# A change to a kernel

A Trainium2 kernel in Tile. Each change is traced through the code before it is run; then its result is given, and at the end why.

## The inputs

From the reference program:

~~~python
D_MODEL = 1024
BATCH = 1
SEQ = 1024
DEPTH = 1
CTX_LEN = 256
GRID_W = 64
D_CONV = 1024
CONV_W = 3
N_Q_HEADS = 8
N_KV_HEADS = 2
HEAD_DIM = 128
GROUP = N_Q_HEADS // N_KV_HEADS
ROPE_THETA = 10000.0
D_FF = 2816
Q_BLOCK = 128
EPS = 1e-6
N_MOD = 9
Q_W = N_Q_HEADS * HEAD_DIM
KV_W = N_KV_HEADS * HEAD_DIM
PIECE_WIDTHS = (D_CONV, D_CONV, D_CONV, Q_W, KV_W, KV_W, 2 * D_MODEL)
D_IN = int(sum(PIECE_WIDTHS))
SPLITS = tuple(int(s) for s in np.cumsum(PIECE_WIDTHS)[:-1])
kernel_name = "hybrid_shortconv_gqa_macaron_dit_layer"
_drawn_inputs = setup_inputs
def setup_inputs(seed: int = 0) -> dict:
    key = jax.random.key(seed)
    ks = jax.random.split(key, 24)
    def nrm(k, shape, scale):
        return jax.random.normal(k, shape, jnp.float32) * scale
    def gain(k, shape):
        return 1.0 + 0.1 * jax.random.normal(k, shape, jnp.float32)
    L = DEPTH
    return {
        "x": nrm(ks[0], (BATCH, SEQ, D_MODEL), 1.0),
        "c": nrm(ks[1], (BATCH, D_MODEL), 1.0),
        "ctx": nrm(ks[2], (BATCH, CTX_LEN, D_MODEL), 1.0),
        "c_ctx": nrm(ks[3], (D_MODEL,), 1.0),
        "w_mod": nrm(ks[4], (L, D_MODEL, N_MOD * D_MODEL), 0.5 * D_MODEL ** -0.5),
        "b_mod": nrm(ks[5], (L, N_MOD * D_MODEL), 0.02),
        "norm1_g": gain(ks[6], (L, D_MODEL)),
        "norm2_g": gain(ks[7], (L, D_MODEL)),
        "norm3_g": gain(ks[8], (L, D_MODEL)),
        "ffn1_w_in": nrm(ks[9], (L, D_MODEL, 2 * D_FF), D_MODEL ** -0.5),
        "ffn1_w_out": nrm(ks[10], (L, D_FF, D_MODEL), D_FF ** -0.5),
        "w_in": nrm(ks[11], (L, D_MODEL, D_IN), D_MODEL ** -0.5),
        "conv_w": nrm(ks[12], (L, CONV_W, D_CONV), CONV_W ** -0.5),
        "q_norm_g": gain(ks[13], (L, HEAD_DIM)),
        "k_norm_g": gain(ks[14], (L, HEAD_DIM)),
        "w_branch_conv": nrm(ks[15], (L, D_CONV, D_MODEL), D_CONV ** -0.5),
        "w_branch_attn": nrm(ks[16], (L, Q_W, D_MODEL), Q_W ** -0.5),
        "w_out": nrm(ks[17], (L, D_MODEL, D_MODEL), D_MODEL ** -0.5),
        "ffn2_w_in": nrm(ks[18], (L, D_MODEL, 2 * D_FF), D_MODEL ** -0.5),
        "ffn2_w_out": nrm(ks[19], (L, D_FF, D_MODEL), D_FF ** -0.5),
        "final_g": gain(ks[20], (D_MODEL,)),
    }
def setup_inputs(seed=0):
    import zlib
    import numpy as np
    out = dict(_drawn_inputs(seed))
    spreads = {}
    factors = {'ctx': 8.0,
     'c_ctx': 5.192,
     'b_mod': 2.722,
     'norm1_g': 3.453,
     'norm3_g': 4.015,
     'q_norm_g': 8.0,
     'k_norm_g': 8.0}
    for name, (base, spread) in spreads.items():
        noise = np.random.default_rng([zlib.crc32(name.encode()), seed]).standard_normal(out[name].shape)
        drawn = base * np.exp(spread * noise) if base else spread * noise
        out[name] = __import__('jax').numpy.asarray(drawn.astype(out[name].dtype))
    for name, factor in factors.items():
        out[name] = (out[name] * factor).astype(out[name].dtype)
    return out
~~~

## The kernel

This version passes the check below. Parts that the changes do not touch are left out, as marked.

~~~python
import math
from contextlib import ExitStack
import concourse.bass as bass
import concourse.tile as tile
from concourse import mybir
from concourse._compat import with_exitstack
from concourse.masks import make_identity
F32 = mybir.dt.float32
F32R = mybir.dt.float32r
I32 = mybir.dt.int32
AF = mybir.ActivationFunctionType
ALU = mybir.AluOpType
AX = mybir.AxisListType
PSUM = bass.MemoryType.PSUM
DRAM = bass.MemoryType.DRAM
P = 128
D = 1024
KD = D // P
L = 1024
CT = 256
FF = 2816
NH = FF // P
HD = 128
# ... lines 24 to 28 left out
O_BG, O_CG, O_VC, O_Q, O_K, O_V, O_GC, O_GA = 0, 1024, 2048, 3072, 4096, 4352, 4608, 5632
C0, C1, CC = ("l", 0, 512), ("l", 512, 512), ("c", 0, CT)
A_BUFS = 38
W_BUFS = 4
AHEAD = 2
SLOT = 1024
# ... lines 35 to 61 left out
):
    nc = tc.nc
    act, dve, pool, pe, sp = nc.scalar, nc.vector, nc.gpsimd, nc.tensor, nc.sync
    const = ctx.enter_context(tc.tile_pool(name="const", bufs=1))
    apool = ctx.enter_context(tc.tile_pool(name="apool", bufs=A_BUFS))
    wpool = ctx.enter_context(tc.tile_pool(name="wpool", bufs=5))
# ... lines 68 to 70 left out
    dram = ctx.enter_context(tc.tile_pool(name="dram", bufs=1, space=DRAM))
    n_tiles = [0]
    def uniq(s):
        n_tiles[0] += 1
        return f"{s}_{n_tiles[0]}"
    def atile(name, shape=(P, SLOT), dt=F32):
        return apool.tile(list(shape), dt, tag="A", name=uniq(name))
    def ttile(name, n=512, dt=F32):
        t = tpool.tile([P, 512], dt, tag="t", name=uniq(name))
        return t[:, :n]
    def small(name, n, dt=F32):
        return spool.tile([P, n], dt, tag=f"s{n}_{name}", name=uniq(name))
    def ps_s(n=512):
        return psum.tile([P, 512], F32, tag="s", name=uniq("ps"), bufs=5)[:, :n]
    def ps_t(n=512):
        return psum.tile([P, 512], F32, tag="t", name=uniq("pt"), bufs=2)[:, :n]
    def ps_o(n=512):
        return psum.tile([P, 512], F32, tag="o", name=uniq("po"), bufs=1)[:, :n]
    strict = [False]
    def matmul(out, w, x, start, stop, pinned=False):
        inst = pe.matmul(out, w, x, start=start, stop=stop)
        if pinned or strict[0]:
            tc.keep_in_program_order(inst)
    def load(out, in_):
        inst = sp.dma_start(out=out, in_=in_)
        if strict[0]:
            tc.keep_in_program_order(inst)
    def transpose(out, in_, pinned=False):
        n = in_.shape[0]
        inst = pe.transpose(out, in_, ident[:n, :n])
        if pinned or strict[0]:
            tc.keep_in_program_order(inst)
    ident = const.tile([P, P], F32, name="ident")
    make_identity(nc, ident[:])
    ones = const.tile([P, 1], F32, name="ones")
    dve.memset(ones[:], 1.0)
    ones_r = const.tile([P, 1], F32R, name="ones_r")
    act.copy(out=ones_r[:], in_=ones[:])
# ... lines 109 to 111 left out
    def load_vectors(group, rows):
        raw = ttile("vraw", P)
# ... lines 114 to 121 left out
        dst = bcol[:] if group == "b" else cols[:, n_vec[0] : n_vec[0] + r0]
# ... lines 123 to 130 left out
    modl = const.tile([P, 72], F32, name="modl")
    modc = const.tile([P, 40], F32, name="modc")
    def split(src, hi, lo, lo_eng=None, hi_eng=None):
        if hi_eng is dve:
            dve.tensor_copy(out=hi, in_=src)
        else:
            act.copy(out=hi, in_=src)
        (lo_eng or dve).tensor_sub(out=lo, in0=src, in1=hi.bitcast(F32))
    def load_w(src, shape, lo_eng=None):
        raw = wpool.tile([P, SLOT], F32, tag="raw", name=uniq("raw"), bufs=3)
# ... lines 141 to 169 stand in the diff
        dve.tensor_scalar(
            out=y[:].bitcast(I32), in0=a.bitcast(I32), scalar1=-0.5, scalar2=1597463007.0,
            op0=ALU.mult, op1=ALU.add,
        )
        for _ in range(3):
            dve.scalar_tensor_tensor(out=t[:], in0=y[:], scalar=-0.5, in1=y[:], op0=ALU.mult, op1=ALU.mult)
            dve.tensor_mul(out=t[:], in0=t[:], in1=a)
            dve.scalar_tensor_tensor(out=y[:], in0=t[:], scalar=1.5, in1=y[:], op0=ALU.add, op1=ALU.mult)
        return y
    def rstd_cols(accs, n, dim):
        nt = n // P
        pss = ps_t(nt)
        for j in range(nt):
            for i, acc in enumerate(accs):
                matmul(
                    pss[:, j : j + 1], acc[:, j * P : (j + 1) * P], ones[:], start=(i == 0),
                    stop=(i == len(accs) - 1), pinned=True,
                )
        a = small("rs_a", nt)
        dve.tensor_scalar(out=a[:], in0=pss, scalar1=dim * EPS, scalar2=None, op0=ALU.add)
        return rsqrt_cols(a[:], nt)
    def bcast(y, n):
        pr = ps_t(n)
# ... lines 193 to 217 stand in the diff
                        )
                yield
            parts = []
            for acc in accs:
# ... lines 222 to 228 stand in the diff
                matmul(pm[:1], ones_r[:], ah, start=True, stop=False, pinned=True)
                matmul(pm[:1], ones_r[:], al, start=False, stop=True, pinned=True)
                row = ttile("mrow")
                act.copy(out=row[:1], in_=pm[:1])
                mcol = small("mcol", 4)
                for j in range(4):
                    sp.dma_start(out=mcol[:, j : j + 1], in_=row[:1, j * P : (j + 1) * P])
                c0 = m * 8 + half * 4
                dve.tensor_add(out=mod[:, c0 : c0 + 4], in0=mcol[:], in1=bcol[:, c0 : c0 + 4])
            yield
    def fetch_mod(m, half):
        raws = []
        for kk in range(KD // 2):
            raw = atile("rawm", (P, 2, 512))
            o = m * D + half * 512
            load(out=raw[:], in_=w_mod[0, kk * 256 : (kk + 1) * 256, o : o + 512].rearrange("(a p) n -> p a n", p=P))
            raws.append(raw)
        return raws
    def first_mod(m, half, raws):
        sc = silu_c[:].rearrange("p (v k) -> p k v", k=KD)
        pr = ps_s()
# ... lines 250 to 252 left out
        act.copy(out=row[:2], in_=pr[:2])
# ... lines 254 to 258 left out
        for v, mod in enumerate((modl, modc)):
            dve.tensor_add(out=mod[:, c0 : c0 + 4], in0=pv2[:, v], in1=bcol[:, c0 : c0 + 4])
    def norm_gain(name, m, gname):
        g = {}
        for s, mod in (("l", modl), ("c", modc)):
            if s == "c" and m >= 5:
                continue
            t = const.tile([P, 8], F32, name=f"{name}_{s}")
            dve.tensor_scalar(
                out=t[:], in0=mod[:, (m + 1) * 8 : (m + 2) * 8], scalar1=1.0, scalar2=math.sqrt(D),
                op0=ALU.add, op1=ALU.mult,
            )
            o = voff[gname]
            dve.tensor_mul(out=t[:], in0=t[:], in1=cols[:, o : o + 8])
            g[s] = t
        return g
    def half_gate(name, m):
        g = {}
        for s, mod in (("l", modl), ("c", modc)):
            if s == "c" and m >= 5:
                continue
            t = const.tile([P, 8], F32, name=f"{name}_{s}")
# ... lines 281 to 295 stand in the diff
        for k in range(KD):
            sq = (acc, acc2)[k] if k < 2 else ttile("sq", n)
            act.activation(out=sq, in_=xs(k, ch), func=AF.Square)
            if k >= 2:
                a, eng = ((acc, dve), (acc2, pool))[k % 2]
                eng.tensor_add(out=a, in0=a, in1=sq)
        dve.tensor_add(out=acc, in0=acc, in1=acc2)
        return acc
    def modulated_norm(xs, hh, hl, ch, gain, mod, m):
        s, o, n = ch
        acc = sum_squares(xs, ch)
        yield
        y = rstd_cols([acc], n, D)
        yield
        pr = bcast(y, n)
        for k in range(KD):
            if k == KD // 2:
                yield
            t = ttile("nt", n)
            dve.tensor_mul(out=t, in0=xs(k, ch), in1=pr)
            dve.tensor_scalar(
                out=t, in0=t, scalar1=gain[s][:, k : k + 1], scalar2=mod[s][:, m * 8 + k : m * 8 + k + 1],
                op0=ALU.mult, op1=ALU.add,
            )
            split(t, hh(k, ch), hl(k, ch), dve if k % 3 == 0 else pool)
        yield
    mods = {"l": modl, "c": modc}
    def run(steps, n=None):
        if n is None:
            for _ in steps:
                pass
# ... lines 327 to 406 stand in the diff
            self.r[i][k] = t
        def modulated(self, out, k, ch, pr):
            dve.tensor_mul(out=out, in0=self.xs(k, ch), in1=pr)
            act.activation(
# ... lines 411 to 433 stand in the diff
            sq = self.acc[0] if d == 0 else ttile("sq")
            act.activation(out=sq, in_=self.xs(d, C1), func=AF.Square)
            if d == KD - 1:
                self.acc.append(sq)
            elif d:
                dve.tensor_add(out=self.acc[0], in0=self.acc[0], in1=sq)
        def norm1(self):
            y = rstd_cols(self.acc, 512, D)
            yield
            pr = bcast(y, 512)
            yield
            for k in range(4):
                f = self.h0[k]
                t22 = ttile("h22")
                if self.plain:
                    self.r[0][k] = atile("h12", (P, 2, 512))
                    t12 = self.r[0][k][:, 0]
                else:
                    t12 = ttile("h12")
                self.modulated(t12, k, C1, pr)
                self.modulated(t22, k + 4, C1, pr)
                self.keep(3, k, t22)
                t1, t2 = ttile("nt"), ttile("nt")
                t3 = ttile("nt")
                pool.tensor_sub(out=t1, in0=t12, in1=f[:, 0])
                dve.tensor_sub(out=t3, in0=t22, in1=t12)
                self.keep(7, k, t3)
                dve.tensor_sub(out=t2, in0=t22, in1=t1)
                self.keep(5, k, t1, pool)
                self.keep(6, k, t2)
                dve.tensor_sub(out=t2, in0=t2, in1=f[:, 1])
                self.keep(4, k, t2, pool)
                yield
        def part_second(self, k):
            t = self.r[0][k]
            h = atile("r0", (P, 2, 512), F32R)
            split(t[:, 0], h[:, 0], h[:, 1])
            self.r[0][k] = h
# ... lines 472 to 519 stand in the diff
            act.copy(out=u, in_=self.product(1))
# ... lines 521 to 528 stand in the diff
                run(norm, 1)
# ... lines 530 to 541 stand in the diff
            p5 = self.product(5)
            dve.tensor_add(out=v, in0=v, in1=p5)
            dve.tensor_add(out=u, in0=u, in1=p5)
            dve.tensor_add(out=u, in0=u, in1=self.product(3))
            return u, v
        def ffn(self, w_o, gate, last_chunks, after):
            def hidden(a, b, j, ch):
                if j % 2 == 0:
                    t = atile("hid", (P, 2, 512), F32R)
                    g = t[:, 0], t[:, 1]
                else:
                    g = ttile("gh", dt=F32R), ttile("gl", dt=F32R)
                act.activation(out=a, in_=a, func=AF.Silu)
                dve.tensor_mul(out=a, in0=a, in1=b)
# ... lines 556 to 562 stand in the diff
                for j in js:
                    u, c = self.next_first()
# ... lines 565 to 577 stand in the diff
                    s, o, n = ch
                    full = (C0, C1)[o // 512]
                    a = o - full[1]
                    for dt in range(KD):
                        po = ps_s(n)
                        c = (dt % 4) * P
                        terms = []
                        for j in (2 * pr, 2 * pr + 1):
                            wt = ws[j, dt // 4]
                            gh, gl = hid[j, full]
                            terms.append((wt[:, 0, c : c + P], wt[:, 1, c : c + P], gh[:, a : a + n], gl[:, a : a + n]))
                        mm3(po, terms)
                        dve.scalar_tensor_tensor(
                            out=xs(dt, ch), in0=po, scalar=gate[:, dt : dt + 1], in1=xs(dt, ch),
                            op0=ALU.mult, op1=ALU.add,
# ... lines 593 to 599 stand in the diff
        toks = []
        for j in range(n // P):
            t = atile("xtok")
            load(out=t[:], in_=src[o + j * P : o + (j + 1) * P, :])
# ... lines 604 to 615 stand in the diff
    load_vectors("b", [("b", b_mod[0])])
    first_mod(1, 0, fetch_mod(1, 0))
# ... lines 618 to 653 stand in the diff
            run(norm1, 1)
        elif t == 3:
            run(turnc)
            load_vectors(1, [
                ("g2", norm2_g[0]), ("g3", norm3_g[0]), ("gf", final_g), ("qg", q_norm_g[0]),
# ... lines 659 to 713 stand in the diff
        a1, b1 = mix.third(u, v)
        return (C0, a0, b0), (C1, a1, b1)
    def gate(dst, j, ch, g):
        act.activation(out=g, in_=g, func=AF.Sigmoid)
        sp.dma_start(out=dst[j, :, ch[1] : ch[1] + 512], in_=g)
    for i in range(KD):
        u = atile("u")
        for ch, cg, vc in mixed():
            dve.tensor_mul(out=u[:, ch[1] : ch[1] + 512], in0=cg, in1=vc)
        run(normc2, 1)
        for ch, bg, gc in mixed():
# ... lines 725 to 728 left out
            for j in (0, 2):
                a, b = max(o, 1 - j), min(o + 512, L + 1 - j)
                ya = y[:, a - o : b - o]
                dve.scalar_tensor_tensor(
                    out=ya, in0=u[:, a + j - 1 : b + j - 1], scalar=col(f"w{j}", i), in1=ya, op0=ALU.mult, op1=ALU.add
                )
            dve.tensor_mul(out=y, in0=y, in1=bg)
            sp.dma_start(out=yd[i, :, o : o + 512], in_=y)
        if i % 2:
            for ch, g0, g1 in mixed():
                gate(gad, i - 1, ch, g0)
                gate(gad, i, ch, g1)
# ... lines 741 to 749 stand in the diff
            for h in range(2)
        ]
    def proj_256(ps, w, ch, o):
        mm3(ps, [
            (h_hi(k, ch)[:, o : o + P], h_lo(k, ch)[:, o : o + P], w[k // 4][0][:, k % 4], w[k // 4][1][:, k % 4])
# ... lines 755 to 765 left out
        ch = CC if kt < 2 else C0 if kt < 6 else C1
# ... lines 767 to 772 left out
        sp.dma_start(out=rope_t[i][:], in_=rope[i])
# ... lines 774 to 778 left out
    def heads2(w, ch, g, dst):
# ... lines 780 to 782 left out
        for b in range(nt // 2):
            ps = ps_s()
# ... lines 785 to 820 left out
        for h in range(2):
            pt = ps_t(n)
            for j in range(nt):
                src = xt[j // 2][:, (j % 2) * 256 + h * HD : (j % 2) * 256 + (h + 1) * HD]
# ... lines 825 to 833 left out
        for ch in (C0, C1):
# ... lines 835 to 845 left out
    before = iter(())
# ... lines 847 to 850 left out
        before = h
# ... lines 852 to 854 left out
    for ch in (C0, C1):
# ... lines 856 to 862 left out
        for ch in (C0, C1):
# ... lines 864 to 878 left out
    class Unit:
        def __init__(self, hd, ch):
            self.hd, self.ch, self.g = hd, ch, hd // (NQ // NKV)
        def begin(self):
            o = self.ch[1]
            self.qs = wpool.tile([P, 2, 512], F32R, tag="wl", name=uniq("qs"), bufs=W_BUFS)
            split(q_f[self.hd][:, o : o + 512], self.qs[:, 0], self.qs[:, 1])
            self.pc = atile("pc", (P, 4, CT))
# ... lines 887 to 899 left out
                pl = wpool.tile([P, SLOT], F32, tag="raw", name=uniq("pl"), bufs=3)
# ... lines 901 to 913 left out
        def turn(self, kt):
            pt = ps_t()
            for qt in range(4):
                src = self.pc[:, qt, kt * P : (kt + 1) * P] if kt < 2 else self.pl[qt][:, (kt - 2) * P : (kt - 1) * P]
                transpose(pt[:, qt * P : (qt + 1) * P], src)
            pts = wpool.tile([P, 2, 512], F32R, tag="wh", name=uniq("pts"), bufs=W_BUFS)
            split(pt, pts[:, 0], pts[:, 1])
            return pts
        def values(self, kt, pts):
            if kt == 0:
                self.po = ps_o()
            po = self.po
# ... lines 926 to 929 left out
        def output(self):
# ... lines 931 to 934 left out
            pr = ps_t()
# ... lines 936 to 941 left out
        def second(self):
            turned = {}
            for kt in range(10 + AHEAD):
                if kt < 10:
                    turned[kt] = self.turn(kt)
                if kt >= AHEAD:
                    self.values(kt - AHEAD, turned.pop(kt - AHEAD))
                yield
            self.output()
# ... lines 951 to 953 left out
    def merge(j, ch):
# ... lines 955 to 958 left out
        sp.dma_start(out=ga, in_=gad[j, :, o : o + 512])
        sp.dma_start(out=z, in_=zd[j, :, o : o + 512])
        ps = ps_s()
# ... lines 962 to 973 left out
    for u in units[1:]:
        before = units[units.index(u) - 1].second()
# ... lines 976 to 979 left out
        run(before)
    before = units[-1].second()
    run(before, 4)
    merge(0, C0)
    run(before, 4)
    merge(1, C0)
    run(before)
    for j in range(KD):
# ... lines 988 to 1006 stand in the diff
            ])
            dve.scalar_tensor_tensor(
                out=xs(d, ch), in0=ps, scalar=modl[:, 40 + d : 41 + d], in1=xs(d, ch), op0=ALU.mult, op1=ALU.add
            )
            if ch == C1:
                fast.square(d)
# ... lines 1013 to 1020 left out
    def final(ch):
        s, o, n = ch
        acc = sum_squares(xs, ch)
# ... lines 1024 to 1030 left out
        for j in range(n // P):
            ot = atile("ot")
            for half in range(2):
                pt = ps_s()
# ... lines 1035 to 1042 left out
    last_chunks = (C0, ("l", 512, 256), ("l", 768, 256))
# ... lines 1044 to 1070 left out
def kernel(**inputs):
# ... lines 1072 to 1078 left out
    for name in _INS:
        a = _np.ascontiguousarray(inputs[name])
        arrays[f"in_{name}_dram"] = a
        args.append(nc.dram_tensor(f"in_{name}_dram", a.shape, _mybir.dt.from_np(a.dtype), kind="ExternalInput").ap())
    a = _rope_tables()
    arrays["in_rope_dram"] = a
    args.append(nc.dram_tensor("in_rope_dram", a.shape, _mybir.dt.from_np(a.dtype), kind="ExternalInput").ap())
    for i, (shape, dtype) in enumerate(_OUTS):
        dt = _mybir.dt.from_np(_np.dtype(dtype))
        args.append(nc.dram_tensor(f"out_{i}_dram", shape, dt, kind="ExternalOutput").ap())
# ... lines 1089 to 1093 left out
~~~

## The check

Each version is built for the chip and then run in the instruction-level simulator with its race detector on. The run must end, and the outputs must be finite and agree with the reference within bounds. A version can fail by a data race, a semaphore race, a deadlock, NaN or inf, wrong values, a read of memory that it has not written, or a refusal by the build. The simulator fills memory that was never written with NaN and refuses most reads of bytes that still belong to an earlier tile. Tile gives a tile its slot at its first write; tiles of one tag take their slots in the order in which the code first writes them, while other ready work may be reordered; a deadlock over slots is found when the kernel is built.

## Change 1, to the kernel above

~~~diff
--- before.py
+++ after.py
@@ -141,29 +141,19 @@
         hi = wpool.tile([P, SLOT], F32R, tag="wh", name=uniq("wh"), bufs=W_BUFS)
         lo = wpool.tile([P, SLOT], F32R, tag="wl", name=uniq("wl"), bufs=W_BUFS)
         a, b = shape
-        load(out=raw[:].rearrange("p (a b) -> p a b", a=a), in_=src)
-        split(raw[:], hi[:], lo[:], lo_eng)
-        v = lambda t: t[:].rearrange("p (a b) -> p a b", a=a)
+        n = a * b
+        v = lambda t: t[:, :n].rearrange("p (a b) -> p a b", a=a)
+        load(out=v(raw), in_=src)
+        split(raw[:, :n], hi[:, :n], lo[:, :n], lo_eng)
         return v(hi), v(lo)
     def load_cols(w, o, lo_eng=None):
         return load_w(w[:, o : o + P].rearrange("(k p) n -> p k n", p=P), (KD, P), lo_eng)
-    def load_rows(w, r, lo_eng=None):
-        return load_w(w[r : r + P, :].rearrange("p (k n) -> p k n", n=P), (KD, P), lo_eng)
     def mm3(ps, terms, k0=0, k1=None):
         last = len(terms) - 1
         for i, (wh, wl, xh, xl) in list(enumerate(terms))[k0:k1]:
             matmul(ps, wh, xh, start=(i == 0), stop=False)
             matmul(ps, wh, xl, start=False, stop=False)
             matmul(ps, wl, xh, start=False, stop=(i == last))
-    def mm3_together(groups, tick):
-        half = len(groups[0][1]) // 2
-        for k in range(half):
-            for ps, terms in groups:
-                mm3(ps, terms, k, k + 1)
-            tick()
-        for ps, terms in groups:
-            mm3(ps, terms, half)
-            tick()
     def rsqrt_cols(a, n):
         y = small("rs_y", n)
         t = small("rs_t", n)
@@ -193,25 +183,18 @@
         for j in range(n // P):
             transpose(pr[:, j * P : (j + 1) * P], y[:, j : j + 1].to_broadcast([P, P]), pinned=True)
         return pr
-    def later_mod(m, raws=None):
+    def later_mod(m):
         nv = 2 if m < 5 else 1
         for half in range(2):
             accs = [ttile(f"macc{v}") for v in range(nv)]
             o = m * D + half * 512
             for k in range(KD):
-                if raws is not None:
-                    raw = raws[half][k // 2][:, k % 2]
-                else:
-                    raw = ttile("rawm")
-                    load(out=raw, in_=w_mod[0, k * P : (k + 1) * P, o : o + 512])
+                raw = ttile("rawm")
+                load(out=raw, in_=w_mod[0, k * P : (k + 1) * P, o : o + 512])
                 for v in range(nv):
                     s = silu_c[:, v * 8 + k : v * 8 + k + 1]
                     if k == 0:
                         dve.tensor_scalar(out=accs[v], in0=raw, scalar1=s, scalar2=None, op0=ALU.mult)
-                    elif m == 2 and v == 1:
-                        t = ttile("mprod")
-                        act.activation(out=t, in_=raw, func=AF.Copy, scale=s)
-                        pool.tensor_add(out=accs[v], in0=accs[v], in1=t)
                     else:
                         dve.scalar_tensor_tensor(
                             out=accs[v], in0=raw, scalar=s, in1=accs[v], op0=ALU.mult, op1=ALU.add
@@ -222,7 +205,7 @@
                 ah, al = ttile("acch", dt=F32R), ttile("accl", dt=F32R)
                 split(acc, ah, al)
                 parts.append((ah, al))
-            for _ in range(3 if m == 2 else 6):
+            for _ in range(6):
                 yield
             for (ah, al), mod in zip(parts, (modl, modc)):
                 pm = ps_t()
@@ -281,15 +264,22 @@
             dve.tensor_scalar(out=t[:], in0=mod[:, m * 8 : (m + 1) * 8], scalar1=0.5, scalar2=None, op0=ALU.mult)
             g[s] = t
         return g
-    class Stream:
-        def __init__(self, name, dt, n_lat=KD, ctx_too=True):
-            self.lat = [atile(f"{name}l{k}", dt=dt) for k in range(n_lat)]
-            self.ctx = [atile(f"{name}c{k}", dt=dt) for k in range(2)] if ctx_too else None
+    class Latents:
+        def __init__(self, name):
+            self.name, self.t = name, {}
+        def pair(self, k, i):
+            if (k, i) not in self.t:
+                self.t[k, i] = atile(self.name, (P, 2, 512))
+            return self.t[k, i]
         def __call__(self, k, ch):
             s, o, n = ch
-            if s == "l":
-                return self.lat[k][:, o : o + n]
-            return self.ctx[k // 4][:, (k % 4) * CT : (k % 4 + 1) * CT]
+            a = o % 512
+            return self.pair(k % 4, o // 512)[:, k // 4, a : a + n]
+    class Context:
+        def __init__(self, name, dt=F32):
+            self.t = [atile(name, (P, 4, CT), dt) for _ in range(2)]
+        def __call__(self, k, ch=CC):
+            return self.t[k // 4][:, k % 4]
     def sum_squares(xs, ch):
         n = ch[2]
         acc, acc2 = ttile("sq_acc", n), ttile("sq_acc2", n)
@@ -327,80 +317,22 @@
         else:
             for _ in range(n):
                 next(steps, None)
-    def ffn(xs, hh, hl, w_i, w_o, gate, chunks, tick, last_chunks=None, after=lambda ch, d: None, ws0=None):
-        for pr in range(NH // 2):
-            js = (2 * pr, 2 * pr + 1)
-            hid, ws, slots = {}, {}, {}
-            def terms(j, i, ch):
-                wh, wl = ws[j][i]
-                return [(wh[:, k], wl[:, k], hh(k, ch), hl(k, ch)) for k in range(KD)]
-            def hidden(j, ch, pa, pb):
-                n = ch[2]
-                if n == CT:
-                    if "c" not in slots:
-                        slots["c"] = atile("hidc", (P, 4, CT), F32R)
-                    g = slots["c"][:, 2 * (j % 2) : 2 * (j % 2) + 2]
-                else:
-                    g = atile("hid", (P, 2, 512), F32R)[:]
-                hid[j, ch] = g
-                sa = ttile("sa", n)
-                act.activation(out=sa, in_=pa, func=AF.Silu)
-                dve.tensor_mul(out=sa, in0=sa, in1=pb)
-                split(sa, g[:, 0], g[:, 1])
-            def products(j, ch):
-                pa, pb = ps_s(ch[2]), ps_s(ch[2])
-                mm3(pa, terms(j, 0, ch))
-                tick(pr)
-                mm3(pb, terms(j, 1, ch))
-                hidden(j, ch, pa, pb)
-                tick(pr)
-            def weights(j):
-                ws[j] = load_cols(w_i, j * P), load_cols(w_i, FF + j * P)
-            if pr == 0:
-                ws.update(ws0 or {})
-                for j in js:
-                    if j not in ws:
-                        weights(j)
-                for ch in chunks:
-                    if ch == C0:
-                        pab = [ps_s() for _ in range(4)]
-                        mm3_together([(pab[i], terms(js[i // 2], i % 2, ch)) for i in range(4)], lambda: tick(0))
-                        for i, j in enumerate(js):
-                            hidden(j, ch, pab[2 * i], pab[2 * i + 1])
-                    else:
-                        for j in js:
-                            products(j, ch)
-            else:
-                for j in js:
-                    weights(j)
-                    for ch in chunks:
-                        products(j, ch)
-            wo = [load_rows(w_o, j * P) for j in js]
-            for ch in chunks if pr < NH // 2 - 1 or last_chunks is None else last_chunks:
-                s, o, n = ch
-                full = ch if s == "c" else (C0, C1)[o // 512]
-                a = o - full[1]
-                for d in range(KD):
-                    po = ps_s(n)
-                    mm3(po, [
-                        (
-                            wo[i][0][:, d], wo[i][1][:, d],
-                            hid[j, full][:, 0, a : a + n], hid[j, full][:, 1, a : a + n],
-                        )
-                        for i, j in enumerate(js)
-                    ])
-                    dve.scalar_tensor_tensor(
-                        out=xs(d, ch), in0=po, scalar=gate[s][:, d : d + 1], in1=xs(d, ch),
-                        op0=ALU.mult, op1=ALU.add,
-                    )
-                    if pr == NH // 2 - 1:
-                        after(ch, d)
+    def out_pieces(w, js):
+        ws = {}
+        for j in js:
+            t = wpool.tile([P, SLOT], F32, tag="raw", name=uniq("raw"), bufs=3)
+            load(t[:], w[j * P : (j + 1) * P, :])
+            for half in range(2):
+                wt = wpool.tile([P, 2, 512], F32R, tag="wh", name=uniq("wo"), bufs=W_BUFS)
+                split(t[:, half * 512 : (half + 1) * 512], wt[:, 0], wt[:, 1])
+                ws[j, half] = wt
+        return ws
     class Winograd:
-        FIRST = 3
-        def __init__(self, xs, gain, mod, m, pairs, plain=False):
+        def __init__(self, xs, gain, mod, m, pairs, plain=False, ahead=3, with_side=False):
             self.xs, self.gain, self.mod, self.m, self.plain = xs, gain, mod, m, plain
             self.r = {i: [None] * 4 for i in range(8)}
-            self.source, self.ahead = self.lefts(pairs), []
+            self.n_ahead, self.side, self.started, self.n_left = ahead, None, [], 0
+            self.source, self.ready = self.lefts(pairs, with_side), []
         def keep(self, i, k, src, lo_eng=None):
             t = atile(f"r{i}", (P, 2, 512), F32R)
             split(src, t[:, 0], t[:, 1], lo_eng)
@@ -411,23 +343,19 @@
                 out=out, in_=out, func=AF.Identity, scale=self.gain[:, k : k + 1],
                 bias=self.mod[:, self.m * 8 + k : self.m * 8 + k + 1],
             )
-        def norm0(self):
+        def norm0(self, in_place=False):
             acc = sum_squares(self.xs, C0)
             yield
             y = rstd_cols([acc], 512, D)
             yield
             pr = bcast(y, 512)
-            self.h0 = []
-            for k in range(4):
-                f = atile("h0", (P, 2, 512))
-                self.h0.append(f)
-                for i in range(2):
-                    self.modulated(f[:, i], k + 4 * i, C0, pr)
-                self.keep(1, k, f[:, 0])
-                self.keep(2, k, f[:, 1], pool)
-                if k == 1:
-                    yield
-            yield
+            self.h0 = [self.xs.pair(k, 0) if in_place else atile("h0", (P, 2, 512)) for k in range(4)]
+            for i in range(2):
+                for k in range(4):
+                    h = self.h0[k][:, i]
+                    self.modulated(h, k + 4 * i, C0, pr)
+                    self.keep(1 + i, k, h, pool if i else None)
+                yield
         def square(self, d):
             if d == 0:
                 self.acc = [ttile("sq_acc")]
@@ -472,48 +400,61 @@
         def parts(self, k, ch):
             t = self.r[(1, 2, 0, 3)[2 * (ch == C1) + k // 4]][k % 4]
             return t[:, 0], t[:, 1]
-        def lefts(self, pairs):
+        def lefts(self, pairs, with_side):
             def cols(src):
                 t = wpool.tile([P, SLOT], F32, tag="raw", name=uniq("raw"), bufs=3)
                 load(t[:].rearrange("p (k n) -> p k n", n=P), src.rearrange("(k p) n -> p k n", p=P))
                 return t[:, :512], t[:, 512:]
             def parts(src):
-                t = wpool.tile([P, 2, 512], F32R, tag="wl", name=uniq("wl"), bufs=W_BUFS)
+                tag = "wh" if self.n_ahead == 4 and 4 <= self.n_left < 8 else "wl"
+                self.n_left += 1
+                t = wpool.tile([P, 2, 512], F32R, tag=tag, name=uniq(tag), bufs=W_BUFS)
                 split(src, t[:, 0], t[:, 1])
                 return t
-            def rest(a, b):
+            def rest(a, b, side):
                 s1, s2, s3 = ttile("s1"), ttile("s2"), ttile("s3")
                 pool.tensor_add(out=s1, in0=b[0], in1=b[1])
                 pool.tensor_sub(out=s2, in0=s1, in1=a[0])
                 yield parts(s2)
                 pool.tensor_sub(out=s3, in0=a[0], in1=b[0])
                 yield parts(s3)
+                if side:
+                    yield parts(b[0])
                 yield parts(b[1])
                 yield parts(s1)
                 pool.tensor_sub(out=s2, in0=a[1], in1=s2)
                 yield parts(s2)
-            for a, _ in pairs[: self.FIRST]:
+            n = self.n_ahead
+            for a, _ in pairs[:n]:
                 yield from map(parts, cols(a))
             for j, (wa, wb) in enumerate(pairs):
                 a, b = cols(wa), cols(wb)
-                if j >= self.FIRST:
+                if j >= n:
                     yield from map(parts, a)
-                yield from rest(a, b)
+                yield from rest(a, b, with_side and j >= n)
+                if with_side and j < n:
+                    yield from map(parts, a + b)
         def prefetch(self, n):
-            while len(self.ahead) < n:
+            while len(self.ready) < n:
                 w = next(self.source, None)
                 if w is None:
                     break
-                self.ahead.append(w)
+                self.ready.append(w)
+        def left(self):
+            self.prefetch(4)
+            return self.ready.pop(0)
+        def terms(self, ps, w, i, k):
+            r = self.r[i][k]
+            wh, wl = (w[:, v, k * P : (k + 1) * P] for v in range(2))
+            matmul(ps, wh, r[:, 0], start=k == 0, stop=False)
+            matmul(ps, wh, r[:, 1], start=False, stop=False)
+            matmul(ps, wl, r[:, 0], start=False, stop=k == 3)
         def product(self, i):
-            self.prefetch(4)
-            w, ps = self.ahead.pop(0), ps_s()
+            w, ps = self.left(), ps_s()
             for k in range(4):
-                r = self.r[i][k]
-                wh, wl = (w[:, v, k * P : (k + 1) * P] for v in range(2))
-                matmul(ps, wh, r[:, 0], start=k == 0, stop=False)
-                matmul(ps, wh, r[:, 1], start=False, stop=False)
-                matmul(ps, wl, r[:, 0], start=False, stop=k == 3)
+                self.terms(ps, w, i, k)
+            if self.side:
+                self.side(i, w)
             return ps
         def first(self):
             u, c = ttile("u"), ttile("c")
@@ -521,8 +462,7 @@
             dve.tensor_add(out=c, in0=u, in1=self.product(2))
             return u, c
         def start(self, norm):
-            self.started = []
-            for _ in range(self.FIRST):
+            for _ in range(self.n_ahead):
                 t = wpool.tile([P, 2, 512], F32, tag="wh", name=uniq("uc"), bufs=W_BUFS)
                 u, c = t[:, 0], t[:, 1]
                 act.copy(out=u, in_=self.product(1))
@@ -530,12 +470,31 @@
                 dve.tensor_add(out=c, in0=u, in1=self.product(2))
                 self.started.append((u, c))
             run(norm)
+        def start_together(self, tick):
+            n = self.n_ahead
+            self.prefetch(2 * n)
+            ws = [self.ready.pop(0) for _ in range(2 * n)]
+            ps, uc = [ps_s() for _ in range(n)], [atile("uc", (P, 2, 512)) for _ in range(n)]
+            for k in range(4):
+                for j in range(n):
+                    self.terms(ps[j], ws[2 * j], 1, k)
+                tick()
+            for j in range(n):
+                act.copy(out=uc[j][:, 0], in_=ps[j])
+                p2 = ps_s()
+                for k in range(4):
+                    self.terms(p2, ws[2 * j + 1], 2, k)
+                dve.tensor_add(out=uc[j][:, 1], in0=uc[j][:, 0], in1=p2)
+                self.started.append((uc[j][:, 0], uc[j][:, 1]))
+                tick()
         def next_first(self):
             return self.started.pop(0) if self.started else self.first()
         def second(self, u):
             v, b = ttile("v"), ttile("b")
             dve.tensor_add(out=u, in0=u, in1=self.product(6))
             dve.tensor_add(out=v, in0=u, in1=self.product(7))
+            if self.side:
+                self.side(0, self.left())
             dve.tensor_sub(out=b, in0=v, in1=self.product(4))
             return v, b
         def third(self, u, v):
@@ -556,7 +515,7 @@
                 split(a, *g)
                 hid[j, ch] = g
             for pr in range(NH // 2):
-                hid, ws = {}, {}
+                hid = {}
                 js = (2 * pr, 2 * pr + 1)
                 if pr == 0:
                     self.start(self.norm1())
@@ -565,13 +524,7 @@
                     v, b = self.second(u)
                     hidden(c, b, j, C0)
                     hidden(*self.third(u, v), j, C1)
-                for j in (2 * pr, 2 * pr + 1):
-                    t = wpool.tile([P, SLOT], F32, tag="raw", name=uniq("raw"), bufs=3)
-                    load(t[:], w_o[j * P : (j + 1) * P, :])
-                    for half in range(2):
-                        wt = wpool.tile([P, 2, 512], F32R, tag="wh", name=uniq("wo"), bufs=W_BUFS)
-                        split(t[:, half * 512 : (half + 1) * 512], wt[:, 0], wt[:, 1])
-                        ws[j, half] = wt
+                ws = out_pieces(w_o, js)
                 if pr < NH // 2 - 1:
                     self.prefetch(3)
                 for ch in (C0, C1) if pr < NH // 2 - 1 else last_chunks:
@@ -593,7 +546,7 @@
                         )
                         if pr == NH // 2 - 1:
                             after(ch, dt)
-    xs = Stream("x", F32)
+    xs, xc = Latents("x"), Context("xc")
     def fetch_tokens(ch):
         s, o, n = ch
         src = x[0] if s == "l" else ctxt[0]
@@ -604,12 +557,12 @@
             toks.append(t)
         return toks
     def turn_tokens(ch, toks, on_act=False):
-        n = ch[2]
+        s, o, n = ch
         for k in range(KD):
             pt = (ps_o if k % 2 else ps_t)(n)
             for j, t in enumerate(toks):
                 transpose(pt[:, j * P : (j + 1) * P], t[:, k * P : (k + 1) * P])
-            (act.copy if on_act or k % 2 else dve.tensor_copy)(out=xs(k, ch), in_=pt)
+            (act.copy if on_act or k % 2 else dve.tensor_copy)(out=(xc if s == "c" else xs)(k, ch), in_=pt)
             if k % 2:
                 yield
     strict[0] = True
@@ -618,36 +571,48 @@
     t0 = fetch_tokens(C0)
     raws = fetch_mod(1, 1)
     run(turn_tokens(C0, t0))
-    h_hi, h_lo = Stream("h1h", F32R), Stream("h1l", F32R)
+    def column_pairs(w, offsets):
+        return [tuple(w[:, o : o + P] for o in ab) for ab in offsets]
+    ffn_offsets = [(j * P, FF + j * P) for j in range(NH)]
+    half1 = Winograd(xs, None, modl, 0, column_pairs(ffn1_w_in[0], ffn_offsets), ahead=4, with_side=True)
     gain1 = {}
-    norm0, norm1, normc = (modulated_norm(xs, h_hi, h_lo, ch, gain1, mods, 0) for ch in (C0, C1, CC))
+    norm0, norm1 = half1.norm0(), half1.norm1()
     run(norm0, 1)
     first_mod(1, 1, raws)
     gain1.update(norm_gain("gain1", 0, "g1"))
-    w0 = {0: (load_cols(ffn1_w_in[0], 0), load_cols(ffn1_w_in[0], FF))}
+    half1.gain = gain1["l"]
+    half1.prefetch(4)
     run(norm0, 1)
     first_mod(0, 0, fetch_mod(0, 0))
     t1 = fetch_tokens(C1)
-    w0[1] = load_cols(ffn1_w_in[0], P, pool), load_cols(ffn1_w_in[0], FF + P, pool)
+    half1.prefetch(8)
     raws = fetch_mod(0, 1)
     tx = fetch_tokens(CC)
-    raws2 = []
     run(norm0, 1)
     run(turn_tokens(C1, t1, True))
     turnc = turn_tokens(CC, tx)
-    gate1 = {}
+    hc_hi, hc_lo = [], []
+    normc = modulated_norm(xc, lambda k, ch: hc_hi[0](k), lambda k, ch: hc_lo[0](k), CC, gain1, mods, 0)
+    xd = dram.tile([KD, P, L], F32, name="xd")
+    cxd = dram.tile([2, P, 4 * CT], F32, name="cxd")
+    hd = dram.tile([NH, P, L], F32, name="hd")
+    zd = dram.tile([KD, P, L], F32, name="zd")
+    yd = dram.tile([KD, P, L], F32, name="yd")
+    gcd = dram.tile([KD, P, L], F32, name="gcd")
+    gad = dram.tile([KD, P, L], F32, name="gad")
     def all_later_mods():
-        yield from later_mod(2, raws2)
-        gate1.update(half_gate("gate1", 2))
-        for m in range(3, 9):
+        for m in range(2, 9):
             yield from later_mod(m)
-    steps, ticks = all_later_mods(), [0]
-    def tick1(pr):
+    def put(ch):
+        for k in range(KD):
+            sp.dma_start(out=xd[k, :, ch[1] : ch[1] + 512], in_=xs(k, ch))
+    ticks, steps = [0], all_later_mods()
+    def tick1():
         ticks[0] += 1
         t = ticks[0]
         if t == 1:
-            raws2.append(fetch_mod(2, 0))
-            run(norm1, 1)
+            for d in range(KD):
+                half1.square(d)
         elif t == 2:
             first_mod(0, 1, raws)
             run(norm0)
@@ -659,55 +624,148 @@
                 ("kg", k_norm_g[0]), ("w0", conv_w[0, 0]), ("w1", conv_w[0, 1]), ("w2", conv_w[0, 2]),
             ])
         elif t == 4:
+            run(norm1, 1)
+        elif t == 5:
+            put(C0)
             run(norm1)
-            raws2.append(fetch_mod(2, 1))
-        elif t == 6:
-            run(normc, 1)
-        elif t == 9:
-            run(normc, 1)
-        elif t == 10:
+            put(C1)
+            for i in range(2):
+                sp.dma_start(out=cxd[i], in_=xc.t[i][:].rearrange("p a b -> p (a b)"))
+    half1.start_together(tick1)
+    strict[0] = False
+    run(normc, 2)
+    c_acc = []
+    hid_c = {}
+    def side(j):
+        pc = ps_o()
+        def do(i, w):
+            if i not in (0, 1, 2, 4):
+                return
+            dst, k0 = pc[:, :CT] if i in (1, 2) else pc[:, CT:], 4 * (i in (2, 4))
+            for k in range(4):
+                wh, wl = (w[:, v, k * P : (k + 1) * P] for v in range(2))
+                xh, xl = hc_hi[0](k0 + k), hc_lo[0](k0 + k)
+                matmul(dst, wh, xh, start=k0 + k == 0, stop=False)
+                matmul(dst, wh, xl, start=False, stop=False)
+                matmul(dst, wl, xh, start=False, stop=k0 + k == 7)
+            if i == 4:
+                if j % 2 == 0:
+                    hid_c[j // 2] = atile("hidc", (P, 4, CT), F32R)
+                g = hid_c[j // 2]
+                sa = ttile("sa", CT)
+                act.activation(out=sa, in_=pc[:, :CT], func=AF.Silu)
+                dve.tensor_mul(out=sa, in0=sa, in1=pc[:, CT:])
+                split(sa, g[:, 2 * (j % 2)], g[:, 2 * (j % 2) + 1])
+        return do
+    def spill(a, b, j, ch):
+        act.activation(out=a, in_=a, func=AF.Silu)
+        dve.tensor_mul(out=a, in0=a, in1=b)
+        sp.dma_start(out=hd[j, :, ch[1] : ch[1] + 512], in_=a)
+    for j in range(NH):
+        late = bool(half1.started)
+        half1.side = None if late else side(j)
+        u, c = half1.next_first()
+        v, b = half1.second(u)
+        spill(c, b, j, C0)
+        spill(*half1.third(u, v), j, C1)
+        if j == 0:
+            hc_hi.append(Context("h1ch", F32R))
+            hc_lo.append(Context("h1cl", F32R))
             run(normc)
-        if t >= 5:
-            run(steps, 1 + t % 2 if pr else 2 if t < 11 else 4 if t < 14 else 1)
-        if t == 10:
-            strict[0] = False
-    gain2 = {}
+        if late:
+            do = side(j)
+            for i in (1, 2, 0, 4):
+                do(i, half1.left())
+        if j >= 2:
+            run(steps, 9)
+        if j % 2:
+            ws = out_pieces(ffn1_w_out[0], (j - 1, j))
+            if j < NH - 1:
+                half1.prefetch(3)
+            if j == 1:
+                c_acc.append(Context("cacc"))
+            g = hid_c.pop(j // 2)
+            for d in range(0, KD, 2):
+                po = ps_s()
+                for e in range(2):
+                    cc = ((d + e) % 4) * P
+                    mm3(po[:, e * CT : (e + 1) * CT], [
+                        (ws[i, d // 4][:, 0, cc : cc + P], ws[i, d // 4][:, 1, cc : cc + P], g[:, 2 * (i % 2)], g[:, 2 * (i % 2) + 1])
+                        for i in (j - 1, j)
+                    ])
+                acc = c_acc[0].t[d // 4][:, d % 4 : d % 4 + 2].rearrange("p a b -> p (a b)")
+                if j == 1:
+                    act.copy(out=acc, in_=po)
+                else:
+                    dve.tensor_add(out=acc, in0=acc, in1=po)
+    gate1 = half_gate("gate1", 2)
+    for d in range(0, KD, 2):
+        t = ttile("cx")
+        src = cxd[d // 4, :, (d % 4) * CT : (d % 4 + 2) * CT]
+        sp.dma_start(out=t, in_=src)
+        for e in range(2):
+            te = t[:, e * CT : (e + 1) * CT]
+            dve.scalar_tensor_tensor(
+                out=te, in0=c_acc[0](d + e), scalar=gate1["c"][:, d + e : d + e + 1], in1=te, op0=ALU.mult, op1=ALU.add
+            )
+        sp.dma_start(out=src, in_=t)
     wi = w_in[0]
-    mix_pairs = []
+    mix_offsets = []
     for i in range(KD):
-        mix_pairs += [(O_CG + i * P, O_VC + i * P), (O_BG + i * P, O_GC + i * P)]
+        mix_offsets += [(O_CG + i * P, O_VC + i * P), (O_BG + i * P, O_GC + i * P)]
         if i % 2:
-            mix_pairs.append((O_GA + (i - 1) * P, O_GA + i * P))
-    mix = Winograd(xs, None, modl, 3, [tuple(wi[:, o : o + P] for o in ab) for ab in mix_pairs], plain=True)
-    h_ctx = [[atile("h2c", dt=F32R) for _ in range(2)] for _ in range(2)]
-    xd = dram.tile([KD, P, L], F32, name="xd")
-    zd = dram.tile([KD, P, L], F32, name="zd")
-    yd = dram.tile([KD, P, L], F32, name="yd")
-    gcd = dram.tile([KD, P, L], F32, name="gcd")
-    gad = dram.tile([KD, P, L], F32, name="gad")
-    def ctx_part(i):
-        return lambda k, ch: h_ctx[i][k // 4][:, (k % 4) * CT : (k % 4 + 1) * CT]
-    norms2 = mix.norm0()
-    normc2 = modulated_norm(xs, ctx_part(0), ctx_part(1), CC, gain2, mods, 3)
-    def after1(ch, d):
-        if ch == C1:
-            if d == 0:
-                run(steps)
-                gain2.update(norm_gain("gain2", 3, "g2"))
-                mix.gain = gain2["l"]
-            mix.square(d)
-            sp.dma_start(out=xd[d], in_=xs.lat[d][:])
-            if d in (1, 2):
-                run(norms2, 1)
-            if d == 3:
-                run(norms2)
-        if ch == CC and d == 0:
-            after1.n1 = mix.norm1()
-            mix.prefetch(4)
-        if ch == CC and d in (1, 5):
-            run(after1.n1, 1)
-    ffn(xs, h_hi, h_lo, ffn1_w_in[0], ffn1_w_out[0], gate1, (C0, C1, CC), tick1, after=after1, ws0=w0)
-    mix.start(after1.n1)
+            mix_offsets.append((O_GA + (i - 1) * P, O_GA + i * P))
+    xs = Latents("x1")
+    mix = Winograd(xs, None, modl, 3, column_pairs(wi, mix_offsets), plain=True)
+    norms2, norm1, gain2 = mix.norm0(in_place=True), mix.norm1(), {}
+    for ch in (C0, C1):
+        o = ch[1]
+        for k in range(KD):
+            sp.dma_start(out=xs(k, ch), in_=xd[k, :, o : o + 512])
+        hs = []
+        for j in range(NH):
+            raw, h = ttile("hraw"), atile("hid", (P, 2, 512), F32R)
+            sp.dma_start(out=raw, in_=hd[j, :, o : o + 512])
+            split(raw, h[:, 0], h[:, 1])
+            hs.append(h)
+        n_done = 0
+        for ds in ((0, 1, 2), (3, 4, 5), (6, 7)):
+            ps = {d: ps_s() for d in ds}
+            for j0, j1 in ((0, 8), (8, 16), (16, NH)):
+                for d in ds:
+                    wh, wl = load_w(
+                        ffn1_w_out[0][j0 * P : j1 * P, d * P : (d + 1) * P].rearrange("(k p) n -> p k n", p=P),
+                        (j1 - j0, P),
+                    )
+                    for j in range(j0, j1):
+                        w, v = wh[:, j - j0], wl[:, j - j0]
+                        matmul(ps[d], w, hs[j][:, 0], start=j == 0, stop=False)
+                        matmul(ps[d], w, hs[j][:, 1], start=False, stop=False)
+                        matmul(ps[d], v, hs[j][:, 0], start=False, stop=j == NH - 1)
+                    n_done += 1
+                    if ch == C0:
+                        run(steps, 4)
+                    elif n_done == 1:
+                        run(steps)
+                        gain2.update(norm_gain("gain2", 3, "g2"))
+                        mix.gain = gain2["l"]
+                    elif n_done in (2, 4, 6, 8):
+                        run(norms2, 1)
+            for d in ds:
+                dve.scalar_tensor_tensor(
+                    out=xs(d, ch), in0=ps[d], scalar=gate1["l"][:, d : d + 1], in1=xs(d, ch),
+                    op0=ALU.mult, op1=ALU.add,
+                )
+                sp.dma_start(out=xd[d, :, o : o + 512], in_=xs(d, ch))
+                if ch == C1:
+                    mix.square(d)
+    mix.prefetch(4)
+    mix.start(norm1)
+    h_ctx = Context("h2ch", F32R), Context("h2cl", F32R)
+    xc = Context("xc2")
+    for i in range(2):
+        sp.dma_start(out=xc.t[i][:].rearrange("p a b -> p (a b)"), in_=cxd[i])
+    normc2 = modulated_norm(xc, h_ctx[0], h_ctx[1], CC, gain2, mods, 3)
     def mixed():
         u, a0 = mix.next_first()
         v, b0 = mix.second(u)
@@ -741,9 +799,9 @@
     for k in range(4):
         mix.part_second(k)
     def h_hi(k, ch):
-        return ctx_part(0)(k, ch) if ch == CC else mix.parts(k, ch)[0]
+        return h_ctx[0](k) if ch == CC else mix.parts(k, ch)[0]
     def h_lo(k, ch):
-        return ctx_part(1)(k, ch) if ch == CC else mix.parts(k, ch)[1]
+        return h_ctx[1](k) if ch == CC else mix.parts(k, ch)[1]
     def load_256(o):
         return [
             load_w(wi[h * 512 : (h + 1) * 512, o : o + 256].rearrange("(k p) n -> p k n", p=P), (4, 256))
@@ -988,19 +1046,16 @@
         for ch in (C0, C1):
             if (j, ch) not in ((0, C0), (1, C0)):
                 merge(j, ch)
-    xs = Stream("x2", F32, ctx_too=False)
+    xs = Latents("x2")
     gain3 = norm_gain("gain3", 6, "g3")
     gate3 = half_gate("gate3", 8)
-    fast = Winograd(xs, gain3["l"], modl, 6, [
-        tuple(ffn2_w_in[0][:, o : o + P] for o in (j * P, FF + j * P)) for j in range(NH)
-    ])
+    fast = Winograd(xs, gain3["l"], modl, 6, column_pairs(ffn2_w_in[0], ffn_offsets))
     first = fast.norm0()
     for ch in (C0, C1):
         o = ch[1]
         for d in range(KD):
             w = load_cols(w_out[0], d * P)
-            if ch == C0:
-                load(xs.lat[d][:], xd[d])
+            load(xs(d, ch), xd[d, :, o : o + 512])
             ps = ps_s()
             mm3(ps, [
                 (w[0][:, k], w[1][:, k], m_hi[k][:, o : o + 512], m_lo[k][:, o : o + 512]) for k in range(KD)
~~~

### Trace

1. The diff, in order.
   - `load_w` slices `[:, :n]`; `load_rows` and `mm3_together` go; `later_mod` loses its m == 2 branch.
   - `Stream` becomes `Latents` (eight `(P, 2, 512)` pairs, tag A) and `Context` (two `(P, 4, CT)` tiles, tag A).
   - The function `ffn` goes; `out_pieces` appears (tags raw, wh).
   - `Winograd` gains `ahead`, `with_side`, `left`, `terms`, `start_together`, in-place `norm0`; early lefts may use wh.
   - The first FFN becomes a Winograd product for latents, with context products in `ps_o`. Hidden values spill to `hd`, x to `xd`, context x to `cxd`; a second pass does the output product.
   - `mix`, `normc2` and `fast` take the new holders.

2. Does the weight stream match its consumers? With n = 4, `lefts` first yields a0, a1 for pairs 0 to 3, eight lefts. `start_together` pops eight: even ones with r1, odd ones with r2. For j = 0, `rest` yields s2, s3, b1, s1, s2' for products 6, 7, 4, 5, 3; then `a + b` yields a0, a1, b0, b1 for the late loop `for i in (1, 2, 0, 4)`. `late` is read before the pop, so it is true for j = 0..3. At j = 4 the yields are a0, a1, s2, s3, b0, b1, s1, s2'; consumers are 1, 2, 6, 7, `self.side(0, self.left())`, 4, 5, 3. j = 21 is identical. The streams agree.

3. Does the context product use the right halves? `k0 = 4 * (i in (2, 4))`: a0 and b0 meet k 0..3, a1 and b1 meet k 4..7. Start falls at k0 + k = 0 and stop at 7. Correct.

4. Two groups share the bank of `pc`. The first ends at i = 2 and the second starts at i = 0 after it. The Trainium skill's PSUM page says `first_mm` clears bits over the bank but not data, so the finished left half survives. `po` also holds two groups, e = 0 and e = 1. Could the second start be issued inside the first? These matmuls are not pinned, and `ws[j-1]` can be ready before `ws[j]`. Tile's treatment of two TensorE instructions on one bank of a tile is queue order, with bank-level dependencies; that keeps written order. This remains the main residual doubt.

5. Early lefts: `n_left` 0..3 use wl and 4..7 use wh, four slots each, so `prefetch(8)` fits. `uc` lies in tag A here, so nothing else needs wh until `out_pieces` at j = 1. Later, `left` tops up to four before the pop; the fifth write waits only for a left already consumed, including its `side` use.

6. Raw has three slots. At j = 1 the generator has pair 2's a and b live; `out_pieces` needs one slot at a time and frees it after two splits. Four wh tiles are written, then read by the eight `mm3` calls. No cycle.

7. PSUM: `start_together` holds four of the five `s` banks. `first_mod` at tick 2 takes the fifth, then the first `p2` does. `norm0` holds one `t` bank; `turn_tokens(C1)` needs `o` and the other `t`. The lines of `first_mod` after its `act.copy` are left out.

8. Order of norm data. r1 is written in the third `run(norm0, 1)`, before the k loop; it uses shift columns 0..3 from `first_mod(0, 0)`. Tick 2 runs `first_mod(0, 1)` before r2 needs columns 4..7. Gain is set after `first_mod(1, 1)`. Tick 1 forms `acc` before tick 2 reads it. C1 tokens are turned before tick 1.

9. Tag A, 38 slots, first FFN. At tick 5, `norm1` adds r3 to r7, twenty tiles: at k = 3, r 28, one h0, xs C1 4, uc 1, xc 2 = 36. `put(C0)` precedes it, so xs C0 can leave. After `put(C1)`: r 28, uc 4, xc 2 = 34. At j = 0, uc0 leaves and hc adds four: 28 + 3 + 2 + 4 = 37. xc leaves, hidc enters: 36. At j = 1 cacc adds two: 28 + 4 + 2 + 1 + 2 = 37. It fits.

10. Tag A, second pass. xs C0 4 plus hid 22 = 26. In C1: xs 8, hid 22, then r1 at n_done 6 and r2 at n_done 8 add eight: 38 exactly. In-place `h0` takes no new tile, and half1's r, hc and cacc have had their last reads. So 38 closes without waiting on the future. `mix.norm1` then adds six per k as each k frees two pairs; hid is free by then. At the end there are 32.

11. The mix loop: 32 r, xc2 2, u 1. Step i = 2 writes the first two `h_ctx` tiles (37) and last reads `xc.t[0]`; i = 3 writes two more, 32 + 1 + 1 + 4 = 38. The previous u leaves on its own progress. Fits.

12. In-place `norm0`: `h = self.h0[k][:, i]` is `xs(k + 4 * i, C0)`, the same bytes, element for element. The old x was sent to `xd` first, and the dependency tracker orders that DMA's read before the overwrite. `norm1` reads h0 as modulated values, as required. `fast` allocates its own h0, so its residual stays.

13. DRAM writers before readers: `put` writes both halves of `xd`; `spill` writes all 22 rows and both chunks of `hd`; `cxd` is written at tick 5, updated in place through `t`, then read to xc2. All are pool tiles, so tracked. The xd slices read for x2 are those rewritten after the gate.

14. Modulation steps: seven m, two halves, 8 + 6 + 1 yields = 210. j = 2..21 runs 180, C0 asks for up to 96 and so runs the last 30. `gate1` needs m = 2, done after 30; `gain2` comes after `run(steps)`. `modc` has 40 columns and only m < 5 writes it.

15. `load_w` shapes: (8, 128) gives n = 1024 and (6, 128) gives 768; slices of raw, hi and lo agree, so no unwritten tail is read. Three `ps_s` groups stay open in separate banks, so starts do not collide. Legality: DVE ops take one PSUM input, pool touches none.

16. Tag t: between iterations `later_mod` may hold four parts beside three s tiles, then u, c, v, b: about eleven. The pool's size is left out; `fast` with gh, gl pairs needs a similar number.

17. Forecast: no fault follows from the printed lines. The riskiest access is the eight r tiles of `mix.norm0` beside 22 hid and 8 x tiles; `self.xs.pair(k, 0) if in_place` closes it at 38. Residual doubts are the unseen temporary pool and the shared-bank groups of step 4. A pass is the likelier result.

Verdict before the run: it passes the check (chance of passing: 75 in 100).

### Result

The version passed the check.

## Why change 1 passed

A near version deadlocked:

~~~text
DeadlockException: Deadlock detected!
Tile wl_70_324 (needed by I-325, InstTensorCopy from kernel.py::136) is waiting for a slot of tag 'wl' of pool 'wpool' (bufs=4); all of that tag's slots are held by wl_46_247, wl_47_250, wl_49_255, wl_50_258.
If the tiles on a line above must be live at the same time, raise bufs= for their tag or give some of them another tag.
  line 1143, in kernel: with _tile.TileContext(nc) as tc:
~~~

From that version to this one:

~~~diff
--- before.py
+++ after.py
@@ -94,5 +94,6 @@
     def load(out, in_):
         inst = sp.dma_start(out=out, in_=in_)
-        tc.keep_in_program_order(inst)
+        if strict[0]:
+            tc.keep_in_program_order(inst)
     def transpose(out, in_, pinned=False):
         n = in_.shape[0]
@@ -406,5 +407,5 @@
                 return t[:, :512], t[:, 512:]
             def parts(src):
-                tag = "wh" if 4 <= self.n_left < 2 * self.n_ahead - 2 else "wl"
+                tag = "wh" if self.n_ahead == 4 and 4 <= self.n_left < 8 else "wl"
                 self.n_left += 1
                 t = wpool.tile([P, 2, 512], F32R, tag=tag, name=uniq(tag), bufs=W_BUFS)
~~~

The place most easily broken is `start_together`. It pops eight lefts, then runs `for k in range(4): for j in range(n): self.terms(ps[j], ws[2 * j], 1, k)`. The left `ws[6]` is read at k = 0, while `ws[0]` is not released until k = 3 and the odd ones are held until the `p2` products after that. `strict[0]` is still true, so these matmuls keep written order. Any wl tile written before left 6 that is read again or first read after k = 0 still holds its slot when left 6 is needed; lefts 0 to 3 are all such tiles.

`tag = "wh" if self.n_ahead == 4 and 4 <= self.n_left < 8 else "wl"` puts lefts 0 to 3 in wl and 4 to 7 in wh, four slots each.

The near version's `2 * self.n_ahead - 2` is 6, so only lefts 4 and 5 went to wh. Left 6 then needed a fifth wl slot. The message says this: `wl_70_324` waits while `wl_46_247`, `wl_47_250`, `wl_49_255` and `wl_50_258` hold all four. The message does not name lefts, but the numbers fit the code: 46 and 47, then 48 for the next raw tile, then 49 and 50 are lefts 0 to 3, and the next tile of tag wl is left 6. With `n_ahead` 3 both conditions select no wh tile. The other line that differs, in `load`, changes nothing in this stretch: `strict[0]` is true until `start_together` has returned, so loads there keep program order in both versions.

The deciding rule, that a tile of a full tag waits for a release, comes from the message; the read order comes from the code. The deadlock was found at build, so nothing reached a chip.

The trace in hindsight. Step 5 decided it: lefts 0 to 3 in wl, 4 to 7 in wh, "four slots each, so `prefetch(8)` fits". It did not spell out that lefts 0 to 3 are still held when the interleaved k loop first reads left 6. Step 17 called the tag A peak of 38 the riskiest access; that count holds (8 x, 22 hid, 8 r), but no run shows it breaking.

Step 7 left part of `first_mod` unseen, and step 16 estimated the temporary pool without its size. The result settles both, as far as slots go, for this build. Step 4's words that queue order "keeps written order" stand for two TensorE instructions on one bank of a tile, pinned or not, and the pass agrees with them.

To carry over. When a loop interleaves several accumulations and so reads prefetched tiles out of release order, count how many must be live at once and check, tag by tag and left by left, that the slots hold them all.
